# A change to a kernel

A Trainium2 kernel in raw Bass. Each change is traced through the code before it is run; then its result is given, and at the end why.

## The inputs

From the reference program:

~~~python
D_MODEL = 1024
BATCH = 1
SEQ = 256
DEPTH = 2
HEAD_DIM = 64
BLOCK_Q = 128
ROPE_THETA = 10000.0
LN_EPS = 1e-5
N_SB_HEADS = D_MODEL // (2 * HEAD_DIM)
N_DSA_HEADS = D_MODEL // (2 * HEAD_DIM)
N_IDX_HEADS = 4
IDX_DIM = 64
DSA_TOPK_MAX = 256
N_DIFF_HEADS = D_MODEL // (2 * HEAD_DIM)
DIFF_DIM = HEAD_DIM
D_FF = ((-(-8 * D_MODEL // 3)) + 255) // 256 * 256
SB_W = N_SB_HEADS * HEAD_DIM
DSA_W = N_DSA_HEADS * HEAD_DIM
EVEN_SPLITS = (SB_W, SB_W, SB_W, DSA_W, HEAD_DIM, HEAD_DIM, N_IDX_HEADS * IDX_DIM, IDX_DIM, N_IDX_HEADS)
EVEN_IN = sum(EVEN_SPLITS)
EVEN_OUT = SB_W + DSA_W
DIFF_W = N_DIFF_HEADS * 2 * DIFF_DIM
N_EVEN = (DEPTH + 1) // 2
N_ODD = DEPTH // 2
ALPHA = (2 * DEPTH) ** 0.25
BETA = (8 * DEPTH) ** -0.25
F32 = jnp.float32
DEPTH_2 = 1
N_META = 16
HGRN_HEADS = 8
HGRN_EXPAND = 128
HGRN_FDIM = HGRN_HEADS * HGRN_EXPAND
HGRN_VDIM = D_MODEL
HGRN_HEAD_V = HGRN_VDIM // HGRN_HEADS
CONV_DIM = D_MODEL
CONV_WIDTH = 3
D_FF_2 = 2816
FFN_CONV_WIDTH = 3
def setup_inputs(seed=0):
    out = dict(first_inputs(seed))
    for name, value in second_inputs(seed + 1).items():
        if name != "x":
            out[name + "_2"] = value
    return out
def setup_inputs(seed=0):
    import zlib
    import numpy as np
    out = dict(_drawn_inputs(seed))
    spreads = {}
    factors = {'lam_q1': 187.456,
     'lam_k1': 36.576,
     'lam_q2': 8.0,
     'lam_k2': 8.0,
     'subln_g': 8.0,
     'lb_param_2': 8.0,
     'attn_norm_w_2': 2.86,
     'hgrn_norm_w_2': 31.603,
     'ffn_norm_w_2': 13.736,
     'ffn_conv_b_2': 20.764,
     'final_norm_w_2': 21.499}
    for name, (base, spread) in spreads.items():
        noise = np.random.default_rng([zlib.crc32(name.encode()), seed]).standard_normal(out[name].shape)
        drawn = base * np.exp(spread * noise) if base else spread * noise
        out[name] = jnp.asarray(drawn.astype(out[name].dtype))
    for name, factor in factors.items():
        out[name] = (out[name] * factor).astype(out[name].dtype)
    return out
~~~

## The kernel

This version passes the check below. Parts that the changes do not touch are left out, as marked.

~~~python
from contextlib import ExitStack
import math
import numpy as np
import concourse.bass as bass
from concourse import mybir
ACT = mybir.ActivationFunctionType
ALU = mybir.AluOpType
AX = mybir.AxisListType
F32 = mybir.dt.float32
F32R = mybir.dt.float32r
I32 = mybir.dt.int32
U32 = mybir.dt.uint32
D = 1024
S = 256
M0 = 16
L2 = M0 + S
LC = L2 + 2
FF = 2816
KD = 8
KF = 22
ALPHA = 4.0 ** 0.25
LAMBDA_INIT = 0.8 - 0.6 * math.exp(-0.3)
EPS1 = 1e-5
EPS2 = 1e-6
NEG = -3.0e38
TOPK = 64
IDX_SCALE = 0.125
BIG = -1.0e30
MAGIC = 1.5 * 2.0 ** 23
TWO_PI = 2.0 * math.pi
# ... lines 31 to 33 left out
SET_EXP = "natural_log_exp_and_others"
SET_SILU = "silu_and_others"
SET_SIG = "sigmoid_and_others"
TOK = slice(M0, L2)
TILES = (slice(0, 128), slice(128, 384))
K_ID, K_INV, K_SGN, K_ONE, K_TRI, K_LM, K_OWN, K_MSB, K_MC, K_END = 0, 128, 129, 130, 162, 290, 370, 402, 530, 658
V_BM, V_LMG, V_LMB, V_LFG, V_LFB, V_SUB, V_HG, V_C = 0, 96, 112, 128, 144, 160, 161, 162
V_LB, V_AN, V_CW, V_FN, V_FCW, V_FCB, V_END = 170, 186, 194, 218, 226, 292, 314
FIRST_MODS = 8
BY_VECTOR = {18, 19, *range(22, 38), 46, 47}
MODS = [(0, ch, s) for s in range(4) for ch in (1, 0)] + [(0, ch, s) for ch in (2, 4, 3, 5) for s in range(4)]
MODS += [(1, ch, s) for ch in (1, 0, 2, 4, 3, 5) for s in range(4)]
def constants():
# ... lines 47 to 56 left out
    c[:, K_OWN:K_OWN + 32] = np.tile(np.eye(32), (4, 1))
# ... lines 58 to 62 left out
    def __init__(self, handle):
        self.handle, self.n, self.due = handle, 0, {0: 0.0}
def due(*marks):
    return max(counter.due[n] for counter, n in marks)
def cols(ap):
    n = 1
    for s in ap.shape[1:]:
        n *= s
    return n
def psum(ap):
    return "PSUM" in str(ap.space).upper()
def columns(*scalars):
    return sum(isinstance(s, bass.AP) for s in scalars)
class Engine:
    LAG, WAKE = 0.13, 0.0
    def __init__(self, engine, handle):
        self.e, self.done, self.clock, self.last, self.mark = engine, Counter(handle), 0.0, None, None
    def wait_ge(self, counter, n):
        if n > 0:
            self.e.wait_ge(counter.handle, n)
            if counter.due[n] + self.WAKE > self.clock:
                self.clock = counter.due[n] + self.WAKE
        return self
    def queued(self, instruction, length):
        self.last, self.mark = instruction, None
        self.clock += length
        return self
    def inc(self, counter=None):
        if self.mark is None:
            counter = counter or self.done
            counter.n += 1
            counter.due[counter.n] = self.clock + self.LAG
            self.last.then_inc(counter.handle, 1)
            self.mark = counter, counter.n
        assert counter is None or counter is self.mark[0]
        return self.mark
    def settle(self):
        return self.wait_ge(*self.inc())
class Tensor(Engine):
    LAG, WAKE = 0.17, 0.07
    def mm(self, out, lhsT, rhs, start, stop, pos=None):
        kw = {} if pos is None else {"tile_position": pos}
        length = cols(out) / 2400.0 + 0.0015 if rhs.dtype == F32R else max(cols(out), cols(lhsT)) / (1200.0 if lhsT.shape[0] == 64 else 600.0) + 0.003
        return self.queued(self.e.matmul(out, lhsT, rhs, start=start, stop=stop, skip_group_check=True, **kw), length if pos is None else max(length * cols(lhsT) / 128, 0.048))
    def tr(self, out, in_, ident):
        return self.queued(self.e.transpose(out, in_, ident), 0.115)
class Scalar(Engine):
    def act(self, out, in_, func, bias=0.0, scale=1.0, accum=None):
        kw = {} if accum is None else {"accum_out": accum}
        if func != ACT.Copy:
            kw["bias"] = bias
        length = (0.05 if psum(in_) else 0.09) + cols(in_) / 1200.0 + 0.093 * (columns(bias, scale) + (accum is not None))
        return self.queued(self.e.activation(out, in_, func, scale=scale, **kw), length)
    def table(self, name):
        self.clock += 1.28
        self.e.preload_act_table_set(name)
class Vector(Engine):
    RATE, FAST = 960.0, 1920.0
    def one(self, out, in_):
        return 0.07 + cols(out) / (self.RATE if psum(in_) else self.FAST)
    def copy(self, out, in_):
        return self.queued(self.e.tensor_copy(out, in_), self.one(out, in_))
    def memset(self, ap, value):
        return self.queued(self.e.memset(ap, value), 0.01 + cols(ap) / self.FAST)
    def tt(self, out, a, b, op):
        return self.queued(self.e.tensor_tensor(out, a, b, op), 0.07 + cols(out) / self.RATE)
    def ts(self, out, a, s1, op0, s2=None, op1=None):
        length = self.one(out, a) + 0.06 * columns(s1, s2)
        if s2 is None:
            return self.queued(self.e.tensor_scalar(out, a, s1, None, op0), length)
        return self.queued(self.e.tensor_scalar(out, a, s1, s2, op0, op1), length)
    def stt(self, out, a, s, b, op0, op1):
        return self.queued(self.e.scalar_tensor_tensor(out, a, s, b, op0, op1), 0.07 + cols(out) / self.RATE + 0.06 * columns(s))
    def red(self, out, in_, op, negate=False):
        return self.queued(self.e.tensor_reduce(out, in_, AX.X, op, negate=negate), 0.07 + cols(in_) / self.RATE)
    def recip(self, out, in_):
        return self.queued(self.e.reciprocal(out, in_), 0.07 + cols(out) / self.RATE)
    def max8(self, out, in_):
        return self.queued(self.e.max(out, in_), 0.07 + cols(in_) / self.RATE)
    def strike(self, out, best, in_, value):
        return self.queued(self.e.match_replace(out, best, in_, value), 0.07 + cols(in_) / self.RATE)
    def where(self, out, mask, data):
        return self.queued(self.e.copy_predicated(out, mask, data), 0.07 + cols(out) / self.RATE)
class Loader(Vector):
    RATE, FAST = 410.0, 1100.0
    end = 0.0
    def dma(self, out, in_, counter):
        Loader.end = max(Loader.end, self.clock + 0.9) + out.shape[0] * cols(out) * 4 / 360.0e3
        counter.n += 16
        counter.due[counter.n] = Loader.end + 0.95
        self.e.dma_start(out, in_).then_inc(counter.handle, 16)
        return counter, counter.n
    def causal(self, ap):
        return self.queued(self.e.affine_select(ap, ap, [[-1, 128]], ALU.is_ge, NEG, 0, 1), 0.3)
class Track:
    def __init__(self, bits):
        self.bits, self.at, self.over = bits, 0.0, False
    def go(self, now):
        while not self.over and self.at <= now:
            at = next(self.bits, "over")
            if at == "over":
                self.over = True
            elif at is None:
                return
            else:
                self.at = at
class Plan:
    def __init__(self):
        self.slots, self.halves = [], []
    def slot(self, w, n0, n, k0=0, k=KD):
        self.slots.append((w.rearrange("(k p) n -> p k n", p=128)[:, k0:k0 + k, n0:n0 + n], k, n))
        return len(self.slots) - 1
    def use(self, *pairs):
        self.halves += pairs
    def whole(self, *slots):
        for s in slots:
            self.use((s, 0), (s, 1))
    def together(self, *slots):
        self.use(*[(s, h) for h in (0, 1) for s in slots])
def plan_weights(D_):
    p = Plan()
    W = D_["w_in_even"][0]
# ... lines 185 to 193 left out
    def out_small(w, order):
        s = [p.slot(w, 256 * g, 256) for g in range(4)]
        a, b = order
        p.use(*[(s[g], h) for g in range(3) for h in (a, b)], (s[3], 0), (s[3], 1))
        return s
    def ffn(l):
        gate, up = [], []
        for s in range(KF // 2):
            gate.append(p.slot(D_["w_gate"][l], 256 * s, 256))
            up.append(p.slot(D_["w_up"][l], 256 * s, 256))
            p.together(gate[s], up[s])
        down = [[p.slot(D_["w_down"][l], 256 * j, 256, k0, k) for k0, k in ((0, 8), (8, 8), (16, 6))] for j in range(4)]
        for d in down:
            p.whole(*d)
        return gate, up, down
    p.even_out = out_small(D_["w_out_even"][0], (0, 1))
    p.ffn0 = ffn(0)
    W = D_["w_in_odd"][0]
# ... lines 212 to 217 left out
    W = D_["w_in_2"][0]
# ... lines 219 to 245 left out
RAW, UNITS = 3, 8
def allocate(nc, ctx):
    m = Memory()
    def sb(name, shape, dt=F32, c=ctx):
        return c.enter_context(nc.sbuf_tensor(name, shape, dt))[:]
# ... lines 251 to 256 left out
    m.CST = sb("CST", [128, K_MSB])
# ... lines 258 to 328 left out
    m.ps = [ctx.enter_context(nc.psum_tensor(f"ps{i}", [128, 512], F32))[:] for i in range(8)]
# ... lines 330 to 334 left out
def diag(ps):
    return ps.rearrange("p (b n) -> p b n", n=256)[:, :, 0:128]
def bc(ap, n):
    return ap.unsqueeze(1).to_broadcast([ap.shape[0], n, ap.shape[1]])
def pair(ap):
    return ap.rearrange("p (b n) -> p b n", b=2)
class Kernel:
    pass
def turn(k, idle=False):
    now = k.pe.clock
    for t in list(k.tracks):
        t.go(now)
        if t.over:
            k.tracks.remove(t)
    weights_ahead(k)
    needed = k.mods_queued < k.mods_soon
    if needed and k.quiet < 3 and not k.sums_first or idle and not k.summing and (needed or k.mods_queued not in BY_VECTOR):
        k.mods.go(now)
def pace(k, when):
    for _ in range(20000):
        at = when()
        if at is not None and at <= k.pe.clock:
            return
        before = k.pe.clock
        turn(k, True)
        if k.pe.clock == before:
            k.pe.clock += 0.05
    raise RuntimeError("the queues wait for each other")
def start(k, bits, first=False):
    t = Track(bits)
    k.tracks.insert(0 if first else len(k.tracks), t)
    return t
def free(k, *banks):
    return all(k.bank[b].n == k.uses[b] for b in banks)
def read_out(k, *banks):
    return due(*((k.bank[b], k.uses[b]) for b in banks))
def emptied(k, *banks):
    while not free(k, *banks):
        yield None
    yield read_out(k, *banks)
    if not free(k, *banks):
        yield from emptied(k, *banks)
def fill(k, *banks):
    assert free(k, *banks)
    for b in banks:
        k.pe.wait_ge(k.bank[b], k.uses[b])
        k.uses[b] += 1
def fill_next(k, *banks):
    pace(k, lambda: read_out(k, *banks) if free(k, *banks) else None)
    fill(k, *banks)
def step(k, slot):
    return 4 if k.plan.slots[slot][1] > 2 else 1
def load_slot(k):
    n = k.loads
    src, rows, width = k.plan.slots[n]
    r = n % RAW
    if n >= RAW:
        k.sp.wait_ge(*k.low[k.plan.last_half[n - RAW]])
    k.sp.dma(k.m.raw[r][:, 0:rows * width].rearrange("p (k n) -> p k n", k=rows), src, k.raw_in[r])
    k.loads += 1
def half_parts(k, n):
    m = k.m
    slot, h = k.plan.halves[n]
    _, rows, width = k.plan.slots[slot]
    k0 = h * step(k, slot)
    kk = min(rows, k0 + step(k, slot)) - k0
    return m.raw[slot % RAW][:, k0 * width:(k0 + kk) * width], m.hi[n % UNITS][:, 0:kk * width], m.lo[n % UNITS][:, 0:kk * width]
def split_high(k):
    n = len(k.high)
    slot, _ = k.plan.halves[n]
    raw, hi, _ = half_parts(k, n)
    k.act.wait_ge(k.raw_in[slot % RAW], 16 * (slot // RAW + 1))
    if n >= UNITS:
        k.act.wait_ge(*k.multiplied[n - UNITS])
    k.high[n] = k.act.act(hi, raw, ACT.Copy).inc()
def split_low(k):
    n = len(k.low)
    raw, hi, lo = half_parts(k, n)
    k.low[n] = k.dve.wait_ge(*k.high[n]).tt(lo, raw, hi.bitcast(F32), ALU.subtract).inc()
def weights_ahead(k):
# ... lines 415 to 418 left out
    while len(k.low) < len(k.high) and due(k.high[len(k.low)]) <= max(now, k.dve.clock) + 0.1:
        split_low(k)
    while len(k.high) < len(plan.halves):
        n = len(k.high)
# ... lines 423 to 430 left out
        if k.quiet and n - k.begun >= 4 - k.quiet:
            return
        split_high(k)
def spare(k):
    while len(k.low) - k.begun < (3, 3, 2, 1)[2 if k.hold and not k.quiet else k.quiet]:
        yield None
def half_of(k, slot, h):
    n = k.plan.number[slot, h]
    pace(k, lambda: due(k.high[n], k.low[n]) if n in k.low else None)
    k.begun = max(k.begun, n + 1)
    _, rows, width = k.plan.slots[slot]
    kk = min(rows, (h + 1) * step(k, slot)) - h * step(k, slot)
    view = lambda a: a[n % UNITS][:, 0:kk * width].rearrange("p (k n) -> p k n", k=kk)
    return n, view(k.m.hi), view(k.m.lo)
def multiply(k, jobs, ks, x, x0, xs, x_low, first, last, fresh=False, spent=(0, 1), read=None):
    pe = k.pe
    for n, i in enumerate(ks):
        pace(k, lambda: due(x_low[x0 + i]) if x_low[x0 + i] else None)
        if fresh:
            pe.wait_ge(*x_low[x0 + i])
# ... lines 451 to 472 left out
def blocks(k, banks, slot, xs, fresh=False):
    m = k.m
    n = xs.stop - xs.start
    shared = len(banks) == 1
    fill_next(k, *banks)
    jobs = [(m.ps[banks[0]][:, i * n:i * n + n] if shared else m.ps[banks[i]][:, 0:n], slot, slice(i * 128, i * 128 + 128), i == 0 or not shared) for i in range(2)]
    return multiply(k, jobs, range(KD), (m.hH, m.hL), 0, xs, k.h_low, True, True, fresh)
def rows(k, b, slot):
# ... lines 481 to 488 left out
                pe.wait_ge(*k.high[number])
            pe.mm(o, m.hH[:, i, xs], hi[:, i % 4, :], i == 0 and r == 0, False)
            pe.mm(o, m.hL[:, i, xs], hi[:, i % 4, :], False, False)
            if r == 0 and i % 4 == 0:
                pe.wait_ge(*k.low[number])
            pe.mm(o, m.hH[:, i, xs], lo[:, i % 4, :], False, i == KD - 1)
            turn(k)
        if i % 4 == 3:
            k.multiplied[number] = pe.inc()
    return pe.inc()
def keep_clock(k, n):
    ones = k.m.ones.rearrange("p a n -> p (a n)")
    for _ in range(n):
        k.pe.mm(k.m.ps[0][:, 0:256], ones[:, 0:128], ones[:, 0:256], True, True)
def begin(k):
    pe, act, dve, pool, sp, m, D_ = k.pe, k.act, k.dve, k.pool, k.sp, k.m, k.D
    RV = m.RV
    vec = lambda a: a.rearrange("l (r p) -> (l r) p", p=128)
    k.rows_in = k.meta_in = k.rope_tables = None
    rows_ = [(2, 16 * i, vec(D_[n])) for i, n in enumerate(("ln_mix_g", "ln_mix_b", "ln_ffn_g", "ln_ffn_b"))]
    rows_ += [(2, 64, D_["subln_g"]), (2, 65, D_["hgrn_norm_w_2"])]
    rows_ += [(3, 0, vec(D_["lb_param_2"])), (3, 16, vec(D_["attn_norm_w_2"])),
              (3, 24, D_["conv_w_2"].rearrange("o l (r p) -> (o l r) p", p=128)), (3, 48, vec(D_["ffn_norm_w_2"]))]
    rows_ += [(4, 0, D_["ffn_conv_w_2"].rearrange("o l (r p) -> (o l r) p", p=128)), (4, 66, vec(D_["ffn_conv_b_2"]))]
    rows_ += [(5, i, D_[n]) for i, n in enumerate(("lam_q1", "lam_k1", "lam_q2", "lam_k2"))]
    c_in = k.act_dma.dma(RV[0:8, 0, :], vec(D_["c"]), k.into["c"])
    ident_in = k.act_dma.dma(m.CST[:, 0:K_TRI], D_["cst"][:, 0:K_TRI], k.into["ident"])
    bm_in = k.act_dma.dma(RV[0:96, 1, :], vec(D_["b_mod"]), k.into["bm"])
    k.first_loads = list("mmxwwmmwwmmwwmmww")
    load_first(k)
    x_in = sp.dma(m.XR, D_["x"].rearrange("b (t p) d -> p (b t) d", p=128), k.into["x"])
    k.first_loads.pop(0)
    load_first(k)
    sp.dma(m.CST[:, K_TRI:K_MSB], D_["cst"][:, K_TRI:K_MSB], k.into["cst"])
    cst_in = sp.dma(m.MSK, D_["cst"][:, K_MSB:K_END], k.into["cst"])
    ident = m.CST[:, K_ID:K_ID + 128]
    dve.memset(m.ones[:, 0, :], 1.0 / D)
    dve.memset(m.ones[:, 1, :], 1.0 / 512)
    dve.memset(m.ones[:, 2, :], 1.0 / 128)
    dve.memset(m.ones[:, 3, :], -1.0)
    dve.memset(m.eps[:, 0:1], EPS1)
    k.ones_done = dve.memset(m.eps[:, 1:2], EPS2).inc()
    act.table(SET_SILU)
    fill(k, 4, 5, 6)
    pe.wait_ge(*k.ones_done)
    keep_clock(k, 1)
    c_turned = pe.wait_ge(*c_in).wait_ge(*ident_in).tr(m.ps[4][:, 0:8], RV[0:8, 0, :], ident[0:8, 0:8]).inc()
    silu = act.wait_ge(*c_turned).act(m.ST[:, 0:8], m.ps[4][:, 0:8], ACT.Silu).inc()
    k.silu_c = dve.wait_ge(*silu).copy(m.SC32, m.ST[:, 0:8].unsqueeze(2).to_broadcast([128, KD, 32])).inc()
    keep_clock(k, 3)
    bm_turned = pe.wait_ge(*bm_in).tr(m.ps[5][:, 0:96], RV[0:96, 1, :], ident[0:96, 0:96]).inc()
    bm = dve.wait_ge(*bm_turned).copy(m.V[:, 0:96], m.ps[5][:, 0:96]).inc()
    keep_clock(k, 5)
    dve.settle()
    for l in range(2):
        for ch in (1, 4):
            v = m.V[:, l * 48 + ch * 8:l * 48 + ch * 8 + 16]
            dve.ts(v, v, 1.0, ALU.add)
    k.b_mod = dve.inc()
    def late_loads():
        while 3 not in k.mod_loaded:
            yield None
        yield due(k.mod_loaded[3])
        pos_in = pool.wait_ge(*k.mod_loaded[3]).dma(m.PI, D_["positions"].to_broadcast([128, S]), k.into["pos"])
        start(k, rope_tables(pos_in))
        while 5 not in k.mod_loaded:
            yield None
        yield due(k.mod_loaded[5])
        k.meta_in = pool.wait_ge(*k.mod_loaded[5]).dma(m.MTR, D_["meta_tokens_2"], k.into["meta"])
        for g, r, src in rows_:
            rows_in = pool.dma(RV[r:r + src.shape[0], g, 0:src.shape[1]], src, k.into["rows"])
        k.rows_in = rows_in
    def rope_tables(pos_in):
        ang, turns, r = m.ANG
        inv, sgn = m.CST[:, K_INV:K_INV + 1], m.CST[:, K_SGN:K_SGN + 1]
        sine = None
        yield due(pos_in)
        dve.wait_ge(*pos_in).wait_ge(*ident_in).copy(ang, m.PI).settle().ts(ang, ang, inv, ALU.mult)
        for out, turn_ in ((m.SIN, 0.0), (m.COS, 0.25)):
            yield dve.clock
# ... lines 569 to 575 left out
            yield dve.clock
            dve.settle().stt(r, turns, -C2, r, ALU.mult, ALU.add).settle().stt(r, turns, -C3, r, ALU.mult, ALU.add)
            yield dve.clock
            dve.settle().ts(r, r, turn_ * TWO_PI, ALU.add, 3.1415925, ALU.min)
            angle = dve.settle().ts(r, r, -3.1415925, ALU.max).inc()
            yield due(angle)
            sine = act.wait_ge(*angle).act(out, r, ACT.Sin, scale=sgn if out is m.SIN else 1.0).inc()
        k.rope_tables = sine
    pace(k, lambda: due(x_in))
    pace(k, lambda: 0.0 if MODS[1] in k.mod else None)
    pe.wait_ge(*x_in)
    k.x_cols = [None] * KD
    def transpose(j2, b):
        for i in range(2):
            for t in range(2):
                at = i * S + t * 128
                pe.tr(m.ps[b][:, at:at + 128], m.XR[:, t, (2 * j2 + i) * 128:(2 * j2 + i + 1) * 128], ident)
        return pe.inc()
    def x_columns(j2, b):
        turned = transpose(j2, b)
        k.x_cols[2 * j2] = k.x_cols[2 * j2 + 1] = act.wait_ge(*turned).act(m.LT[:, 512 * j2:512 * j2 + 512], m.ps[b], ACT.Copy).inc(k.bank[b])
        return turned
    pe.wait_ge(*silu)
    x_columns(0, 4)
    modulated(k, 0)
    modulated(k, 1)
    pe.wait_ge(*bm)
    x_columns(1, 5)
    x_columns(2, 6)
    fill(k, 4)
    turned = x_columns(3, 4)
    turn(k)
    def centred():
        yield k.pe.clock + 40.0
        mean = m.ST[:, 56:58]
        dve.wait_ge(*x_in).red(mean, m.XR, ALU.add).settle().ts(mean, mean, 1.0 / D, ALU.mult).settle()
        dve.wait_ge(*turned)
        for t in range(2):
            less = dve.ts(m.XR[:, t, :], m.XR[:, t, :], mean[:, t:t + 1], ALU.subtract).inc()
        while not k.q:
            yield None
        for j2 in range(4):
            b = 4 + j2 % 2
            yield from emptied(k, b)
            fill(k, b)
            pe.wait_ge(*less)
            columns_ = transpose(j2, b)
            yield due(columns_)
            X = m.XA[:, 2 * j2:2 * j2 + 2, M0:]
            k.x[2 * j2] = k.x[2 * j2 + 1] = act.wait_ge(*columns_).act(X, pair(m.ps[b]), ACT.Copy, scale=ALPHA).inc(k.bank[b])
    k.q = {}
    start(k, late_loads())
    start(k, centred())
    def masks():
        yield due(cst_in)
        dve.wait_ge(*cst_in).copy(m.idR, ident).copy(m.msbR, m.MSK[:, 0:128])
        k.masks = dve.copy(m.mcR, m.MSK[:, 128:256]).inc()
    start(k, masks())
def vectors(k, lane):
    pe, act, dve, m = k.pe, k.act, k.dve, k.m
    ident = m.CST[:, K_ID:K_ID + 128]
    b0, b1 = 4 + 2 * lane, 5 + 2 * lane
    p0, p1 = m.ps[b0], m.ps[b1]
    while k.rows_in is None:
        yield None
    yield due(k.rows_in, k.meta_in)
    yield from emptied(k, b0, b1)
    fill(k, b0, b1)
    pe.wait_ge(*k.rows_in)
    for g, n, at in ((2, 66, V_LMG), (3, 56, V_LB), (4, 88, V_FCW)):
        pe.tr(p0[:, at:at + n], m.RV[0:n, g, :], ident[0:n, 0:n])
    rows_turned = pe.tr(p0[0:64, 320:324], m.RV[0:4, 5, 0:64], ident[0:4, 0:4]).inc()
    pe.wait_ge(*k.meta_in)
    for j in range(KD):
        pe.tr(p1[:, j * M0:(j + 1) * M0], m.MTR[:, j * 128:(j + 1) * 128], ident[0:M0, 0:M0])
    meta_turned = pe.inc()
    yield due(meta_turned)
# ... lines 653 to 679 left out
def load_mod(k):
    n = k.mod_loads
    l, ch, s = MODS[n]
    src = k.D["w_mod"][l].rearrange("(k p) n -> p k n", p=128)
    if n < FIRST_MODS:
        src = src[:, :, ch * D + s * 256:ch * D + s * 256 + 256]
    else:
# ... lines 687 to 689 left out
    if n >= len(k.m.MW):
        k.sp.wait_ge(*k.mod_sums[n - 2 if n >= FIRST_MODS else b])
    k.mod_loaded[n] = k.sp.dma(k.m.MW[b].rearrange("p (k n) -> p k n", k=src.shape[1]), src, k.mod_in[b])
    k.mod_loads += 1
def modulation(k):
    def bank_of(n):
        while MODS[n] not in k.mod:
            yield None
        yield due(k.mod[MODS[n]])
    for n, (l, ch, s) in enumerate(MODS):
        b = n if n < len(k.m.MW) else n % 2
        yield due(k.mod_loaded[n], k.silu_c)
        if n < FIRST_MODS:
            if n > 1:
                yield from bank_of(n - 2)
            first_mod(k, n, b)
            start(k, quarter_chunk(k, n), True)
            continue
        if s % 2 == 0:
            yield from bank_of(n - 1)
        if n in BY_VECTOR:
            yield from vector_mod(k, n, b)
        else:
            tensor_mod(k, n, b)
            if s % 2:
                yield from half_chunk(k, n, k.mod_sums[n])
        k.mods_queued += 1
def load_first(k):
    while k.first_loads:
        n = k.mod_loads if k.first_loads[0] == "m" else k.loads
        if k.first_loads[0] == "m" and (n < len(k.m.MW) or n % 2 in k.mod_sums):
            load_mod(k)
        elif k.first_loads[0] == "w" and (n < RAW or k.plan.last_half[n - RAW] in k.low):
            load_slot(k)
        else:
            return
        k.first_loads.pop(0)
def more_mods(k):
    if k.mod_loads < len(MODS):
        load_mod(k)
def first_mod(k, n, b):
    pe, m = k.pe, k.m
    ps = m.ps[(3, 7)[n % 2]]
    pe.wait_ge(*k.mod_loaded[n])
    if n == 0:
        pe.wait_ge(*k.silu_c)
    elif n > 1:
        pe.wait_ge(*k.mod[MODS[n - 2]])
    for i in range(4):
        for g in range(4):
            c = g // 2 * 4 + i
            at = 256 * c + g % 2 * 128
            pe.mm(ps[32 * g:32 * g + 32, 0:128], m.SC32[:, c, :], m.MW[b][:, at:at + 128], i == 0, i == 3, pos=(0, 32 * g))
    k.mod_sums[n] = pe.inc()
    if n < 2:
        keep_clock(k, 2 - n)
    if k.first_loads:
        load_first(k)
    elif n >= FIRST_MODS - 2:
        more_mods(k)
    k.mods_queued += 1
def quarter_chunk(k, n):
    pe, dve, m = k.pe, k.dve, k.m
    l, ch, s = MODS[n]
    ps, at = m.ps[(3, 7)[n % 2]], 128 * (n % 2)
    yield due(k.mod_sums[n])
    row = dve.wait_ge(*k.mod_sums[n]).copy(m.MR[:, at:at + 128], ps[:, 0:128]).inc()
    yield due(row)
    k.turned = pe.wait_ge(*row).tr(ps[:, 128:256], m.MR[:, at:at + 128], m.CST[:, K_ID:K_ID + 128]).inc()
    yield due(k.turned)
    c0 = l * 48 + ch * 8 + 2 * s
    dve.wait_ge(*k.turned)
    if n == 0:
        dve.wait_ge(*k.b_mod)
    mod = m.MOD[:, c0:c0 + 2]
    dve.red(mod, ps[:, 128:256].rearrange("p (h j n) -> p j h n", j=2, n=32)[:, :, :, 0], ALU.add)
    k.mod[l, ch, s] = dve.settle().tt(mod, mod, m.V[:, V_BM + c0:V_BM + c0 + 2], ALU.add).inc()
def tensor_mod(k, n, b):
    pe, m = k.pe, k.m
    s = MODS[n][2]
    pe.wait_ge(*k.mod_loaded[n])
    if s % 2 == 0:
        pe.wait_ge(*k.mod[MODS[n - 1]])
    for i in range(4):
        for g in range(4):
            at = 512 * i + 128 * g
            pe.mm(m.ps[3][32 * g:32 * g + 32, 0:128], m.SC32[:, s % 2 * 4 + i, :], m.MW[b][:, at:at + 128], s % 2 == i == 0, s % 2 == 1 and i == 3, pos=(0, 32 * g))
    k.mod_sums[n] = pe.inc()
    more_mods(k)
def vector_mod(k, n, b):
    pe, dve, m = k.pe, k.dve, k.m
    l, ch, s = MODS[n]
    dve.wait_ge(*k.mod_loaded[n])
    for i in range(4):
        c = s % 2 * 4 + i
        w, by = m.MW[b][:, 512 * i:512 * i + 512], m.SC32[:, c, 0:1]
        if c == 0:
            dve.wait_ge(*k.turned).ts(m.MR, w, by, ALU.mult)
        else:
            dve.settle().stt(m.MR, w, by, m.MR, ALU.mult, ALU.add)
        if i == 3:
            k.mod_sums[n] = dve.inc()
        yield dve.clock - 0.5
        yield from spare(k)
    more_mods(k)
    if s % 2:
        yield due(k.mod_sums[n])
        pe.wait_ge(*k.mod_sums[n])
        for g in range(4):
            sums = pe.mm(m.ps[3][32 * g:32 * g + 32, 0:128], m.CST[:, K_ONE:K_ONE + 32], m.MR[:, 128 * g:128 * g + 128], True, True, pos=(0, 32 * g)).inc()
        yield from half_chunk(k, n, sums)
def half_chunk(k, n, sums):
    pe, dve, m = k.pe, k.dve, k.m
    l, ch, s = MODS[n]
    yield due(sums)
    row = dve.wait_ge(*sums).copy(m.MR[:, 0:128], m.ps[3][:, 0:128]).inc()
    yield due(row)
    k.turned = pe.wait_ge(*row).tr(m.ps[3][:, 128:256], m.MR[:, 0:128], m.CST[:, K_ID:K_ID + 128]).inc()
    yield due(k.turned)
    c0 = l * 48 + ch * 8 + s // 2 * 4
    k.mod[l, ch, s] = dve.wait_ge(*k.turned).tt(m.MOD[:, c0:c0 + 4], m.ps[3][:, 128:256:32], m.V[:, V_BM + c0:V_BM + c0 + 4], ALU.add).inc()
def mod_columns(k, l, ch, j=0, n=8):
    c0 = l * 48 + ch * 8 + j
    return k.m.MOD[:, c0:c0 + n]
def modulated(k, j):
    act, dve, m = k.act, k.dve, k.m
    t = m.LT[:, 256 * j:256 * j + 256]
    scale, shift = (0, 1, j // 2), (0, 0, j // 2)
    pace(k, lambda: due(k.mod[scale], k.mod[shift]) if scale in k.mod and shift in k.mod else None)
    x = dve.wait_ge(*k.x_cols[j]).wait_ge(*k.mod[scale]).wait_ge(*k.mod[shift]).ts(t, t, mod_columns(k, 0, 1, j, 1), ALU.mult, mod_columns(k, 0, 0, j, 1), ALU.add).inc()
    hi = act.wait_ge(*x).act(m.hH[:, j, TOK], t, ACT.Copy).inc()
    k.h_low[j] = dve.wait_ge(*hi).tt(m.hL[:, j, TOK], t, m.hH[:, j, TOK].bitcast(F32), ALU.subtract).inc()
def even(k):
    m, P = k.m, k.plan
    h = (m.hH, m.hL)
    k.rope_jobs, k.roped = [], {}
    banks = (0, 1, 2, 4, 5, 6)
    widths = (128, 128, 128, 68) + (128,) * 8
    y = [None] * 6
    for s in range(4):
        if s > 0:
            modulated(k, 2 * s)
            modulated(k, 2 * s + 1)
        jobs = []
        for i, w in enumerate(widths):
            bank, n, wide = banks[i // 2], i % 2, i >= 4
            at = 128 * (i - 4 * wide)
            jobs.append((m.ps[bank][0:w, n * S:n * S + S], P.even_first[s][wide], slice(at, at + w), n == 0))
        if s == 0:
            fill_next(k, 0, 1)
            keep_clock(k, 1)
            multiply(k, jobs[:4], (0, 1), h, 0, TOK, k.h_low, True, False, True)
            fill_next(k, *banks[2:])
            multiply(k, jobs[4:], (0, 1), h, 0, TOK, k.h_low, True, False)
        elif s < 3:
            multiply(k, jobs, (0, 1), h, 2 * s, TOK, k.h_low, False, False, True)
        else:
            y[0] = y[1] = multiply(k, jobs[:4], (0, 1), h, 2 * s, TOK, k.h_low, False, True, True)
            start(k, keys(k, y[:2]))
            y[2:] = [multiply(k, jobs[4:], (0, 1), h, 2 * s, TOK, k.h_low, False, True)] * 4
    pace(k, lambda: due(k.rope_tables) if k.rope_tables else None)
    k.mods_soon = 8
    k.act.table(SET_EXP)
    k.k_, k.v, k.scored, k.chosen = {}, {}, None, None
    start(k, ropes(k, 4))
    start(k, index(k))
    start(k, by_act(k, y[3], 4, m.QS[:, 2:4, :], 0.125, k.q, 1))
    start(k, by_dve(k, y[5], 6, m.KS[:, 2:4, :], k.k_, 1))
    start(k, by_act(k, y[2], 2, m.QS[:, 0:2, :], 0.125, k.q, 0))
    start(k, by_dve(k, y[4], 5, m.KS[:, 0:2, :], k.k_, 0))
    start(k, vectors(k, 1))
    jobs = [lambda k, lane, c=c: stick(k, lane, c) for c in range(4)] + [lambda k, lane, c=c: dsa(k, lane, c) for c in range(4)]
    for i in range(2):
        start(k, lane_of(k, i, jobs))
    rest = P.even_rest
    start(k, by_dve(k, rows(k, 2, rest[0]), 2, m.VS[:, :, 0:256], k.v, 0))
    k.mods_soon = 10
    start(k, by_act(k, rows(k, 1, rest[1]), 1, m.VS[:, :, 256:512], 1.0, k.v, 1))
    k.mods_soon = 14
    for i, b in enumerate((0, 2)):
        if i:
            k.mods_soon = 18
        k.rope_jobs.append((blocks(k, (b,), rest[2 + i], TOK), b, m.RD[:, 4 + 2 * i:6 + 2 * i, :], 0.125, 2 + i))
def by_act(k, y, b, out, scale, result, key):
    yield due(y)
    result[key] = k.act.wait_ge(*y).act(out, pair(k.m.ps[b]), ACT.Copy, scale=scale).inc(k.bank[b])
def by_dve(k, y, b, out, result, key):
    yield due(y)
    result[key] = k.dve.wait_ge(*y).copy(out, pair(k.m.ps[b])).inc(k.bank[b])
def lane_of(k, i, jobs):
    while jobs:
        yield from jobs.pop(0)(k, i)
def keys(k, y):
    pe, act, dve, m = k.pe, k.act, k.dve, k.m
# ... lines 884 to 898 left out
    pe.wait_ge(*below)
    for i, (n, at) in enumerate(((64, 0), (4, 128))):
        for r in range(2):
            pe.tr(ps[:, at + r * n:at + r * n + n], low[i][64:64 + n, r * 128:r * 128 + 128], m.CST[64:64 + n, K_ID + 64:K_ID + 64 + n])
    turned = pe.inc()
    yield due(turned)
    dve.wait_ge(*turned).copy(m.VD, ps[:, 0:128].rearrange("p (r n) -> p r n", r=2))
    k.v_dsa = dve.ts(m.WIX, ps[:, 128:136].rearrange("p (r n) -> p r n", r=2), 0.5, ALU.mult).inc(k.bank[0])
def ropes(k, n):
# ... lines 908 to 910 left out
    for i in range(n):
# ... lines 912 to 927 left out
        yield due(swapped)
        dve.settle().wait_ge(*swapped).wait_ge(*k.rope_tables).tt(out, out, bc(m.COS, 2), ALU.mult)
        dve.tt(pair(tmp), pair(tmp), bc(m.SIN, 2), ALU.mult)
        done = dve.settle().tt(out, out, pair(tmp), ALU.add).inc()
        k.roped[key] = done
def index(k):
    pe, act, dve, pool, m = k.pe, k.act, k.dve, k.pool, k.m
    while 1 not in k.roped or k.vectors is None:
        yield None
    yield due(k.roped[1])
    yield from emptied(k, 4, 5, 6, 7)
    pe.wait_ge(*k.roped[1])
    logits, relu = [None] * 4, [None] * 4
    for hd in range(4):
        pb, ps = hd % 2 * 64, m.ps[4 + hd]
        qi, ki = m.RD[pb:pb + 64, 1 + hd // 2, :], m.RD[pb:pb + 64, 3, :]
        fill(k, 4 + hd)
        pe.mm(ps[:, 0:128], qi[:, 0:128], ki[:, 0:128], True, True)
        logits[hd] = pe.mm(ps[:, 128:384], qi[:, 128:256], ki, False, True).inc()
# ... lines 947 to 950 left out
    for hd in range(4):
        yield due(relu[hd])
        dve.wait_ge(*relu[hd])
        if hd:
            dve.settle()
        for n, sl in enumerate(TILES):
            r, w = m.t4[hd][:, sl], m.WIX[:, n, hd:hd + 1]
            if hd == 0:
# ... lines 959 to 968 left out
    for r in range(TOPK // 8):
        out = m.CUR[r % 2]
        for n, sl in enumerate(TILES):
            dve.max8(m.M8[:, n, :], cur[:, sl])
        dve.settle()
        for n, sl in enumerate(TILES):
            dve.strike(out[:, sl], m.M8[:, n, :], cur[:, sl], NEG)
        cur = out
# ... lines 977 to 980 left out
def stick(k, lane, c):
    pe, act, dve, m = k.pe, k.act, k.dve, k.m
    tri, none = m.CST[:, K_TRI:K_TRI + 128], m.ones[:, 3, :]
    b0, b1 = banks = (4 + 2 * lane, 5 + 2 * lane)
    while c // 2 not in k.q or c // 2 not in k.k_ or k.scored is None:
        yield None
    yield due(k.q[c // 2], k.k_[c // 2])
    yield from emptied(k, b0, b1)
    scores, soft, plus, sums, weights = ([None] * 2 for _ in range(5))
    ps = [m.ps[b] for b in banks]
    a, o = (m.t4[2 * lane][:, 0:384], m.t4[2 * lane + 1][:, 0:384]), (m.l4[2 * lane][:, 0:384], m.l4[2 * lane + 1][:, 0:384])
    pe.wait_ge(*k.q[c // 2]).wait_ge(*k.k_[c // 2]).wait_ge(*k.masks)
    act.wait_ge(*k.scored)
    fill(k, b0, b1)
    for i in range(2):
        p = slice(64 * i, 64 * i + 64)
# ... lines 997 to 1017 left out
    pe.wait_ge(*weights[1]).wait_ge(*k.v[c // 2])
    for r, (ks, qs) in enumerate(((slice(0, 256), slice(0, 256)), (slice(256, 384), slice(128, 256)))):
        for i in range(2):
            v = m.VS[:, r, 64 * (2 * c + i):64 * (2 * c + i) + 64]
            pe.mm(ps[0][64 * i:64 * i + 64, qs], v, a[i][:, ks], r == 0, r == 1)
    yield from heads_out(k, b0, c, pe.inc())
def heads_out(k, b, c, out):
    act, dve, m = k.act, k.dve, k.m
    while k.vectors is None or k.x[KD - 1] is None:
        yield None
    yield due(out)
    hi = act.wait_ge(*out).wait_ge(*k.vectors).wait_ge(*k.x[KD - 1]).act(m.oH[:, c, :], m.ps[b][:, 0:S], ACT.Copy).inc()
    yield due(hi)
    k.o_low[c] = dve.wait_ge(*hi).tt(m.oL[:, c, :], m.ps[b][:, 0:S], m.oH[:, c, :].bitcast(F32), ALU.subtract).inc(k.bank[b])
def dsa(k, lane, c):
    pe, act, dve, m = k.pe, k.act, k.dve, k.m
    ident = m.CST[:, K_ID:K_ID + 128]
    b0, b1 = banks = (4 + 2 * lane, 5 + 2 * lane)
    while 2 + c // 2 not in k.roped or k.chosen is None:
        yield None
    yield due(k.roped[2 + c // 2], k.chosen)
    yield from emptied(k, b0, b1)
    ps = [m.ps[b] for b in banks]
    s, pt = (m.t4[2 * lane], m.t4[2 * lane + 1]), (m.l4[2 * lane], m.l4[2 * lane + 1])
    scores, sums, scaled, turned, weights = ([None] * 2 for _ in range(5))
    st = m.ST[:, 16 + 8 * lane:24 + 8 * lane]
    pe.wait_ge(*k.roped[2 + c // 2]).wait_ge(*k.v_dsa).wait_ge(*k.chosen).wait_ge(*k.masks)
    fill(k, b0, b1)
    for i in range(2):
        p = slice(64 * i, 64 * i + 64)
# ... lines 1048 to 1052 left out
    for i in range(2):
        yield due(scores[i])
        dve.wait_ge(*scores[i])
        for n, sl in enumerate(TILES):
            most = dve.red(st[:, 2 * i + n:2 * i + n + 1], ps[i][:, sl], ALU.max, negate=True).inc()
        yield due(most)
# ... lines 1059 to 1072 left out
        turned[i] = pe.inc()
# ... lines 1074 to 1150 left out
    ident = m.CST[:, K_ID:K_ID + 128]
    j = h // 2
    b = 4 + lane
    while (0, j) not in k.roped or (1, j) not in k.roped or not k.normed:
# ... lines 1155 to 1193 left out
    turned = pe.inc()
    while j not in k.v:
# ... lines 1196 to 1222 left out
    turned = pe.inc()
# ... lines 1224 to 1227 left out
def layer_norm(k, where, l, chunk, g, b, to=None, x=None, freed=None, early=True):
    pe, act, dve, pool, m = k.pe, k.act, k.dve, k.pool, k.m
    LT = [m.LT[:, 256 * i:256 * i + 256] for i in range(9)]
# ... lines 1231 to 1239 left out
    T = lambda i: m.T[:, i, TOK]
    X = lambda i: m.XA[:, i, TOK]
# ... lines 1242 to 1246 left out
    def maps():
# ... lines 1248 to 1253 left out
        else:
# ... lines 1255 to 1257 left out
            yield due(k.mod[l2, ch, 3], k.vectors)
            dve.wait_ge(*k.mod[l2, ch, 3]).wait_ge(*k.vectors)
            dve.tt(hs, g, mod_columns(k, l2, ch + 1), ALU.mult)
            dve.tt(hb, b, mod_columns(k, l2, ch + 1), ALU.mult)
# ... lines 1262 to 1301 left out
    while (l, chunk, 3) not in k.mod:
        yield None
    dve.wait_ge(*k.mod[l, chunk, 3])
    if to is None:
        dve.memset(k.mean_row[:, 0:M0], 0.0)
        dve.memset(k.rstd_row[:, 0:M0], 1.0)
    def residual(j):
        bank, c0 = where[j]
        last = where[j + 1:j + 2] != [(bank, S)]
        td[j] = dve.wait_ge(*k.y[j]).wait_ge(*k.x[j]).stt(T(j), m.ps[bank][:, c0:c0 + S], gate[:, j:j + 1], X(j), ALU.mult, ALU.add).inc(k.bank[bank] if last else None)
    def arrived(j):
        while j not in k.y:
            yield None
        yield due(k.y[j])
    def square(j):
        squared[j] = act.wait_ge(*td[j]).act(sq[j], T(j), ACT.Square).inc()
# ... lines 1318 to 1356 left out
    def less_mean(*blocks_):
        for i in blocks_:
            e[i] = dve.tt(T(i), T(i), ms, ALU.subtract).inc()
# ... lines 1360 to 1367 left out
    while early and None in k.x_low[0:4]:
# ... lines 1369 to 1371 left out
    while early and None in k.x_low:
# ... lines 1373 to 1424 left out
FRESH = (2, 4, 5, 0)
def fresh(k, slots):
    m = k.m
    fill_next(k, *FRESH)
    jobs = [(m.ps[FRESH[2 * i + n]][:, 0:S + 2], slot, slice(n * 128, n * 128 + 128), True) for i, slot in enumerate(slots) for n in range(2)]
    return multiply(k, jobs, range(KD), (m.hH, m.hL), 0, slice(M0 - 2, L2), k.x_low, True, True, True, (0, 1), k.x_read)
# ... lines 1431 to 1454 left out
    before = k.mods_soon
# ... lines 1456 to 1466 left out
def gated(k, s, banks, y):
# ... lines 1468 to 1486 left out
    if s == 0:
# ... lines 1488 to 1490 left out
        yield due(silu)
        dve.wait_ge(*silu)
        for n in range(2):
            u = dve.stt(half[n], f[2 + n], c[2 + n], half[n], ALU.add, ALU.mult).inc()
    else:
        silu = act.act(sg, m.ps[banks[0]], ACT.Silu).inc(k.bank[banks[0]])
        yield due(silu)
        u = dve.wait_ge(*silu).tt(sg, sg, m.ps[banks[1]], ALU.mult).inc(k.bank[banks[1]])
    yield due(u)
    uh, ul = m.uH[:, 2 * s:2 * s + 2, :], m.uL[:, 2 * s:2 * s + 2, :]
# ... lines 1501 to 1514 left out
        sq, X = m.T[:, j, 0:n], m.XA[:, j, n0:]
# ... lines 1516 to 1552 left out
def hybrid(k):
# ... lines 1554 to 1562 left out
    def forget(j, b, y):
        while k.mean is None:
            yield None
        yield due(y, k.mean)
        f, c = parts(j)
        dve.wait_ge(*y).wait_ge(*k.mean).copy(c, m.ps[b][:, L2:LC]).settle()
        products[j] = dve.stt(f, k.mean_row, c[:, 0:1], m.ps[b][:, 0:L2], ALU.mult, ALU.add).inc(k.bank[b])
    def gates():
        while None in k.h_low or None in products:
# ... lines 1572 to 1588 left out
    VC = m.LT[0:M0, 704:1728]
    ident = m.CST[:, K_ID:K_ID + 128]
# ... lines 1591 to 1601 left out
        turned = pe.tr(p2[0:M0, 256:384], m.T[:, j, 256:272], ident).inc()
# ... lines 1603 to 1606 left out
    def query(j, b, y):
        while None in k.f:
            yield None
        yield due(y)
        if j == 0:
            act.table(SET_SILU)
        k.q[j] = act.wait_ge(*y).act(m.Q[:, j, 14:], m.ps[b][:, 0:L2 - 14], ACT.Silu).inc(k.bank[b])
        if j == KD - 1:
            act.table(SET_EXP)
    order = iter([(0, 2), (1, 4)] * 2 + [(0, 3), (1, 2)] * 14)
    def project(slot, n0, evacuate, s, fresh=False):
        banks = next(order)
        y = blocks(k, banks, slot, slice(n0, L2), fresh)
        for i in range(2):
            start(k, evacuate(2 * s + i, banks[i], y))
# ... lines 1622 to 1640 left out
    def cgate(j, b, y):
        yield due(y)
        while j >= 4 and conv[j - 4] is None:
            yield None
        act.wait_ge(*y)
        if j >= 4:
            act.wait_ge(*conv[j - 4])
        gated_[j] = act.act(m.S2[j % 4][:, 0:260], m.ps[b][:, 0:260], ACT.Copy).inc(k.bank[b])
    def xconv(j, b, y):
        while gated_[j] is None:
            yield None
        yield due(y, gated_[j])
        c, Y = m.S2[j % 4][:, 0:260], m.YB[:, j, :]
        cx = dve.wait_ge(*gated_[j]).wait_ge(*y).tt(c, c, m.ps[b][:, 0:260], ALU.mult).inc(k.bank[b])
        yield due(cx)
        tap = act.wait_ge(*cx).act(Y, c[:, 0:258], ACT.Copy, scale=col(V_CW, j)).inc()
        yield due(tap)
        dve.wait_ge(*tap).stt(Y, c[:, 1:259], col(V_CW + 8, j), Y, ALU.mult, ALU.add)
        conv[j] = dve.settle().stt(Y, c[:, 2:260], col(V_CW + 16, j), Y, ALU.mult, ALU.add).inc()
    def bgate(j, b, y):
        while conv[j] is None:
            yield None
        yield due(y, conv[j])
        Y = m.YB[:, j, :]
        yb[j] = dve.wait_ge(*y).wait_ge(*conv[j]).tt(Y, Y, m.ps[b][:, 0:258], ALU.mult).inc(k.bank[b])
# ... lines 1666 to 1668 left out
    OT = m.T[:, :, 14:]
# ... lines 1670 to 1672 left out
        while None in yb or not all(t.over for t in lanes):
# ... lines 1674 to 1686 left out
        while None in ya:
# ... lines 1688 to 1710 left out
        both = dve.settle().tt(r, r, OT[:, j, :], ALU.add).inc()
# ... lines 1712 to 1722 left out
def recur(k, lane, VC):
    pe, act, dve, m = k.pe, k.act, k.dve, k.m
    ident = m.CST[:, K_ID:K_ID + 128]
    hs = slice(4 * lane, 4 * lane + 4)
    Q, K, F, W = m.Q[:, hs, :], m.K[:, hs, :], m.F[:, hs, :], m.W[lane]
    X = (m.LT[:, 1856:2400], m.LB[:, 0:544])[lane].rearrange("p (h n) -> p h n", h=4)
    CC = m.LT[0:M0, 1728 + 64 * lane:1792 + 64 * lane].rearrange("p (h n) -> p h n", h=4)
    SQ = [m.LB[:, at:at + 258] for at in (544 + 516 * lane, 802 + 516 * lane)]
    A = m.T[:, 4 * lane, 0:256].rearrange("p (g n) -> p g n", g=8)
# ... lines 1732 to 1734 left out
    while None in k.q[hs] or None in k.k_[hs] or k.v[4 * lane] is None:
# ... lines 1736 to 1847 left out
    for h in range(4):
        j = 4 * lane + h
        V = m.VAB[:, :, j * 128:j * 128 + 128]
# ... lines 1851 to 1874 left out
def hybrid_out(k):
# ... lines 1876 to 1882 left out
    def residual(j, b, y):
        yield due(y)
        X = m.XA[:, j, 14:]
        k.x_new[j] = dve.wait_ge(*y).wait_ge(*k.x[j]).tt(X, X, m.ps[b][:, xs], ALU.add).inc(k.bank[b])
# ... lines 1887 to 1903 left out
def ffn2(k):
    pe, act, dve, sp, m, D_, P = k.pe, k.act, k.dve, k.sp, k.m, k.D, k.plan
    fnw_in = sp.wait_ge(*k.out2).dma(m.FNW, D_["final_norm_w_2"].rearrange("(o n) -> o n", o=1).to_broadcast([128, D]), k.into["fnw"])
    HR = m.T.rearrange("p j n -> p (j n)")[:, 0:2 * D].rearrange("p (r n) -> p r n", r=2)
    residual = {}
    def by_rows():
        while None in k.h_low:
# ... lines 1911 to 1922 left out
    def convolved(s, banks, y):
# ... lines 1924 to 1958 left out
        yield due(conv)
        silu = act.wait_ge(*conv).act(c, c, ACT.Silu).inc()
        yield due(silu)
        dve.wait_ge(*silu)
        if s == 0:
            dve.tt(pair(c), pair(c), bc(r[:, 2:S + 2], 2), ALU.mult).settle()
# ... lines 1965 to 1988 left out
    bank = {(0, 0): 3, (0, 512): 4, (1, 0): 5, (1, 512): 6, (1, 768): 7}
# ... lines 1990 to 2011 left out
    for r in range(2):
# ... lines 2013 to 2029 left out
        by_dve = dve.wait_ge(*scale).ts(rows_[:, 0:768], rows_[:, 0:768], rstd, ALU.mult).inc()
        stored = sp.wait_ge(*by_dve).wait_ge(*by_act).dma(k.out[0, r * 128:r * 128 + 128, :], rows_, k.stored)
    sp.wait_ge(*stored)
def program(nc, args, out):
    with ExitStack() as ctx:
# ... lines 2035 to 2037 left out
        sem = lambda name: ctx.enter_context(nc.semaphore(name))
        k.pe, k.act, k.dve = Tensor(nc.tensor, sem("pe_done")), Scalar(nc.scalar, sem("act_done")), Vector(nc.vector, sem("dve_done"))
        k.pool, k.sp = Loader(nc.gpsimd, sem("pool_done")), Loader(nc.sync, None)
        k.act_dma = Loader(nc.scalar, None)
        k.raw_in = [Counter(sem(f"raw{i}_in")) for i in range(RAW)]
        k.mod_in = [Counter(sem(f"mod{i}_in")) for i in range(6)]
        k.into = {n: Counter(sem(n + "_in")) for n in ("c", "ident", "cst", "bm", "x", "rows", "pos", "meta", "fnw")}
        k.stored = Counter(sem("stored"))
        k.bank, k.uses = [Counter(sem(f"bank{i}_read")) for i in range(8)], [0] * 8
# ... lines 2047 to 2049 left out
        k.mod_loaded, k.mod_sums, k.mod, k.vectors, k.normed = {}, {}, {}, None, []
        k.x, k.h_low, k.o_low = ([None] * KD for _ in range(3))
        Loader.end = 0.0
        P = k.plan
# ... lines 2054 to 2057 left out
        def norm(where, l, chunk, at_g, at_b, *rest, **more):
            k.y = {}
            return layer_norm(k, where, l, chunk, g(at_g, l), g(at_b, l), *rest, **more)
# ... lines 2061 to 2080 left out
_INS = ['x', 'c', 'positions', 'w_mod', 'b_mod', 'w_in_even', 'w_out_even', 'w_in_odd', 'lam_q1', 'lam_k1', 'lam_q2', 'lam_k2',
# ... lines 2082 to 2084 left out
_OUTS = [((1, 256, 1024), 'float32')]
def kernel(**inputs):
# ... lines 2087 to 2095 left out
    for name in _INS + ["cst"]:
        a = arrays[f"in_{name}_dram"]
        args[name] = nc.dram_tensor(f"in_{name}_dram", a.shape, _mybir.dt.from_np(a.dtype), kind="ExternalInput").ap()
    shape, dtype = _OUTS[0]
    out = nc.dram_tensor("out_0_dram", shape, _mybir.dt.from_np(_np.dtype(dtype)), kind="ExternalOutput").ap()
# ... lines 2101 to 2104 left out
~~~

## The check

Each version is built for the chip and then run in the instruction-level simulator with its race detector on. The run must end, and the outputs must be finite and agree with the reference within bounds. A version can fail by a data race, a semaphore race, a deadlock, NaN or inf, wrong values, a read of memory that it has not written, or a refusal by the build. The simulator fills memory that was never written with NaN and refuses most reads of bytes that still belong to an earlier tile.

## Change 1, to the kernel above

~~~diff
--- before.py
+++ after.py
@@ -504,7 +504,7 @@
     pe, act, dve, pool, sp, m, D_ = k.pe, k.act, k.dve, k.pool, k.sp, k.m, k.D
     RV = m.RV
     vec = lambda a: a.rearrange("l (r p) -> (l r) p", p=128)
-    k.rows_in = k.meta_in = k.rope_tables = None
+    k.rows_in = k.meta_in = k.rope_tables = k.b_mod = None
     rows_ = [(2, 16 * i, vec(D_[n])) for i, n in enumerate(("ln_mix_g", "ln_mix_b", "ln_ffn_g", "ln_ffn_b"))]
     rows_ += [(2, 64, D_["subln_g"]), (2, 65, D_["hgrn_norm_w_2"])]
     rows_ += [(3, 0, vec(D_["lb_param_2"])), (3, 16, vec(D_["attn_norm_w_2"])),
@@ -512,7 +512,7 @@
     rows_ += [(4, 0, D_["ffn_conv_w_2"].rearrange("o l (r p) -> (o l r) p", p=128)), (4, 66, vec(D_["ffn_conv_b_2"]))]
     rows_ += [(5, i, D_[n]) for i, n in enumerate(("lam_q1", "lam_k1", "lam_q2", "lam_k2"))]
     c_in = k.act_dma.dma(RV[0:8, 0, :], vec(D_["c"]), k.into["c"])
-    ident_in = k.act_dma.dma(m.CST[:, 0:K_TRI], D_["cst"][:, 0:K_TRI], k.into["ident"])
+    ident_in = sp.dma(m.CST[:, 0:K_TRI], D_["cst"][:, 0:K_TRI], k.into["ident"])
     bm_in = k.act_dma.dma(RV[0:96, 1, :], vec(D_["b_mod"]), k.into["bm"])
     k.first_loads = list("mmxwwmmwwmmwwmmww")
     load_first(k)
@@ -536,9 +536,9 @@
     silu = act.wait_ge(*c_turned).act(m.ST[:, 0:8], m.ps[4][:, 0:8], ACT.Silu).inc()
     k.silu_c = dve.wait_ge(*silu).copy(m.SC32, m.ST[:, 0:8].unsqueeze(2).to_broadcast([128, KD, 32])).inc()
     keep_clock(k, 3)
+    pace(k, lambda: 0.0 if 0 in k.mod_sums else None)
     bm_turned = pe.wait_ge(*bm_in).tr(m.ps[5][:, 0:96], RV[0:96, 1, :], ident[0:96, 0:96]).inc()
     bm = dve.wait_ge(*bm_turned).copy(m.V[:, 0:96], m.ps[5][:, 0:96]).inc()
-    keep_clock(k, 5)
     dve.settle()
     for l in range(2):
         for ch in (1, 4):
@@ -591,19 +591,18 @@
                 at = i * S + t * 128
                 pe.tr(m.ps[b][:, at:at + 128], m.XR[:, t, (2 * j2 + i) * 128:(2 * j2 + i + 1) * 128], ident)
         return pe.inc()
-    def x_columns(j2, b):
-        turned = transpose(j2, b)
+    def x_columns(j2, b, turned):
         k.x_cols[2 * j2] = k.x_cols[2 * j2 + 1] = act.wait_ge(*turned).act(m.LT[:, 512 * j2:512 * j2 + 512], m.ps[b], ACT.Copy).inc(k.bank[b])
-        return turned
-    pe.wait_ge(*silu)
-    x_columns(0, 4)
-    modulated(k, 0)
-    modulated(k, 1)
-    pe.wait_ge(*bm)
-    x_columns(1, 5)
-    x_columns(2, 6)
-    fill(k, 4)
-    turned = x_columns(3, 4)
+    fill(k, 2)
+    pe.wait_ge(*silu).wait_ge(*bm)
+    turned = [transpose(j2, b) for j2, b in enumerate((4, 5, 6, 2))]
+    x_columns(0, 4, turned[0])
+    split_high(k)
+    modulated(k, 0, split_low)
+    modulated(k, 1, split_high)
+    for j2, b in ((1, 5), (2, 6), (3, 2)):
+        x_columns(j2, b, turned[j2])
+    turned = turned[3]
     turn(k)
     def centred():
         yield k.pe.clock + 40.0
@@ -705,6 +704,8 @@
             first_mod(k, n, b)
             start(k, quarter_chunk(k, n), True)
             continue
+        if n == FIRST_MODS:
+            yield from bank_of(n - 2)
         if s % 2 == 0:
             yield from bank_of(n - 1)
         if n in BY_VECTOR:
@@ -753,6 +754,8 @@
     l, ch, s = MODS[n]
     ps, at = m.ps[(3, 7)[n % 2]], 128 * (n % 2)
     yield due(k.mod_sums[n])
+    while k.b_mod is None:
+        yield None
     row = dve.wait_ge(*k.mod_sums[n]).copy(m.MR[:, at:at + 128], ps[:, 0:128]).inc()
     yield due(row)
     k.turned = pe.wait_ge(*row).tr(ps[:, 128:256], m.MR[:, at:at + 128], m.CST[:, K_ID:K_ID + 128]).inc()
@@ -770,6 +773,8 @@
     pe.wait_ge(*k.mod_loaded[n])
     if s % 2 == 0:
         pe.wait_ge(*k.mod[MODS[n - 1]])
+    if n == FIRST_MODS:
+        pe.wait_ge(*k.mod[MODS[n - 2]])
     for i in range(4):
         for g in range(4):
             at = 512 * i + 128 * g
@@ -811,13 +816,15 @@
 def mod_columns(k, l, ch, j=0, n=8):
     c0 = l * 48 + ch * 8 + j
     return k.m.MOD[:, c0:c0 + n]
-def modulated(k, j):
+def modulated(k, j, between=None):
     act, dve, m = k.act, k.dve, k.m
     t = m.LT[:, 256 * j:256 * j + 256]
     scale, shift = (0, 1, j // 2), (0, 0, j // 2)
     pace(k, lambda: due(k.mod[scale], k.mod[shift]) if scale in k.mod and shift in k.mod else None)
     x = dve.wait_ge(*k.x_cols[j]).wait_ge(*k.mod[scale]).wait_ge(*k.mod[shift]).ts(t, t, mod_columns(k, 0, 1, j, 1), ALU.mult, mod_columns(k, 0, 0, j, 1), ALU.add).inc()
     hi = act.wait_ge(*x).act(m.hH[:, j, TOK], t, ACT.Copy).inc()
+    if between:
+        between(k)
     k.h_low[j] = dve.wait_ge(*hi).tt(m.hL[:, j, TOK], t, m.hH[:, j, TOK].bitcast(F32), ALU.subtract).inc()
 def even(k):
     m, P = k.m, k.plan
~~~

### Trace

1. The diff, hunk by hunk.
 - `k.b_mod` starts as None.
 - The `ident` load into `CST[:, 0:K_TRI]` moves from the scalar queue to the sync queue, same counter.
 - A `pace` on `0 in k.mod_sums` comes before `bm_turned`; `keep_clock(k, 5)` (bank 0) goes.
 - The four x transposes are queued together into banks 4, 5, 6, 2, replacing 4, 5, 6, 4; `fill(k, 2)` replaces the second `fill(k, 4)`. Explicit `split_high`, `split_low`, `split_high` are put among the copies.
 - Modulation 8 also waits for modulation 6, on the host side and on PE.
 - `quarter_chunk` yields until `k.b_mod` is set.
 - `modulated` gains a hook `between`.

2. The `ident` load. `ident_in = sp.dma(...)` is the first sync DMA and has no wait before it. Its counter gets one increment of 16. PE waits with `wait_ge(*ident_in)` before `c_turned`, the first reader. The later load writes `CST[:, K_TRI:K_MSB]`, columns from 162, disjoint from 0 to 161. Can `masks` read `ident` on the vector engine too early? That engine earlier waited `silu`, ACT waited `c_turned`, and PE waited `ident_in`. The chain stands whichever queue starts the DMA; the Trainium skill's DMA page says the full count of 16 means all the data landed.

3. The new `pace`. Can it spin for ever? `modulation` for n = 0 yields `due(k.mod_loaded[0], k.silu_c)`. `load_first` has queued loads 0 and 1 (the list begins "mm"), and `k.silu_c` is assigned three lines earlier. `first_mod` then sets `k.mod_sums[0]`, and the lambda returns 0.0. The initial `quiet`, `summing` and `mods_soon` are in left-out lines of `program`; the printed `pace` on `MODS[1]`, present before, needs the same turn condition to pass. On PE the order becomes modulation 0 sums, then the b_mod transpose. The first waits only for a sync DMA with no wait ahead of it and for `silu_c`, both already queued, so no cycle forms.

4. The hold in `quarter_chunk`. If track 0 is advanced before `k.b_mod` is set, it reaches `while k.b_mod is None: yield None`, and `go` returns. If load 1 is due, `first_mod(1)` also queues, into bank 7. Trip n = 2 first yields `due(k.mod_loaded[2], k.silu_c)` and then goes through `bank_of(0)`. After `bm`, `dve.settle()` and the four adds, `k.b_mod = dve.inc()` is set, and both tracks go during the paces that follow, for `x_in` and for `MODS[1]`. Does quarter 1, inserted ahead of quarter 0, read V without a wait on `k.b_mod`? Its `dve.settle()` before the final `tt` waits for a vector count taken after those adds on the same in-order queue. That orders the V bytes. `k.turned` may be replaced by the other track's later mark; this only strengthens the wait, since the row copy that the later transpose needs is already queued.

5. Bank accounting. `fill(k, 4, 5, 6)` sets uses to 1 each. `fill(k, 2)` asserts 0 == 0 and sets uses[2] to 1. The four `x_columns` calls raise banks 4, 5, 6 and 2 to 1. In `even`, `fill_next(k, *banks[2:])` covers 2, 4, 5, 6: each has n = 1 and uses = 1, so PE waits for 1 and takes the second use. Bank 4 now has one use instead of two, and its counter one increment instead of two, so they agree. Banks 0 and 1 stay at 0, as before; bank 0 holds only PE's clock keepers.

6. Overwrites in those banks. Bank 4 held the turned c read by `silu`, bank 5 the turned b_mod read by `bm`. `pe.wait_ge(*silu).wait_ge(*bm)` precedes all sixteen transposes. Bank 6 and bank 2 had no earlier reader. While ACT reads bank 4, PE writes 5, 6 and 2. The skill's PSUM page makes a collision a matter of one bank and quadrant; these are different banks, and each ACT copy waits for its own `turned[j2]`. `pe.wait_ge(*x_in)` still comes before the transposes.

7. Names. `turned` becomes a list and then `turned[3]`, a counter and number pair. `centred` is defined after that and does `dve.wait_ge(*turned)` before writing XR in place. Mark 3 is on the last transpose, and matmuls complete in program order, so every XR read is covered.

8. The hand-called splits. Can `split_low` look up a missing `k.high[n]`? The prior state has len(low) ≤ len(high) = h. `split_high` makes it h + 1. In `modulated(k, 0, split_low)` a looping `pace` might let `weights_ahead` take the low first. The pace needs `MODS[0]` and `MODS[1]` due by the PE clock. Both were queued before the transposes, which add 16 × 0.115 = 1.84 to that clock after the x wait; each vector mark is due about 0.4 after its queueing point. So the pace most likely returns at once, and split high h, low h, high h + 1 follow. Much vector work queued ahead could delay this, and the guard lines of `weights_ahead` are left out, so this is a residual doubt rather than a fault.

9. Are the raw bytes there? `split_high` waits `raw_in[slot % RAW]` for 16·(slot//RAW + 1). `load_first` after the x load queues slots 0 and 1, then modulations 2 and 3 (six `mod_in` counters, presumably six buffers), then slot 2. With slots of two k-blocks (the plan lines are left out) h is probably 0, by the modelled arrival of the first weight after x. The waits at slot 0 are then satisfied by an independent DMA. `n >= UNITS` is not reached. Unit 0 and unit 1 have no prior reader in `multiplied`.

10. Queue cycles. ACT: copy 0, high 0, hi(0), hi(1), high 1, copies 1 to 3. Vector: ts(0), low 0, hL(0), ts(1), hL(1). ts(0) waits copy 0; hi(0) waits ts(0); low 0 waits high 0, which stands ahead of hi(0); hL(0) waits hi(0). Each wait points to something earlier in the other queue. LT columns 0 to 511 are written by copy 0, and 512 onwards by the later copies, so `ts` in place meets no other write.

11. Modulation 8. `MODS[8]` is (0, 2, 0), not in `BY_VECTOR`, and uses bank 3. Quarter 6 also reads bank 3. `bank_of(6)` ensures that the key exists before `pe.wait_ge(*k.mod[MODS[n - 2]])`, so there is no lookup error. The wait orders the vector read before the bank's reuse. Quarter 6 advances independently of modulation 8, so it cannot wait on it.

12. Weighing. The riskiest new access is bank 2's x transpose followed by the projection; `pe.wait_ge(k.bank[b], k.uses[b])` in `fill` closes it with value 1. The second risk, the hand-called splits against `weights_ahead`, leans on clocks but comes out ordered. No fault was met, so a pass is the forecast.

Verdict before the run: it passes the check (chance of passing: 88 in 100).

### Result

The version passed the check. It also gave the right result on a Trainium2 chip.

## Why change 1 passed

A near version failed with a data race:

~~~text
PsumBankConflict: PSUM bank conflict (core 0): PE WRITE(ps3) and the earlier DVE READ(ps3) both use PSUM bank 3, partitions 0-31, and nothing orders them: the earlier instruction is DVE instruction #76 and engine PE is only synchronized with DVE instructions through #75.
Prior Instruction I-712 : DVE TensorReduce wait:S[pe_done]>=26 out=[dt.float32@MOD_set+14:[[96, 128], [1, 2]]] in=[dt.float32@ps3_set+128:[[512, 128], [32, 2], [64, 2]]] op=AluOpType.add axis=AxisListType.X negate=False  update:S[dve_done]++1
[cut]
~~~

From that version to this one:

~~~diff
--- before.py
+++ after.py
@@ -599,8 +599,6 @@
     x_columns(0, 4, turned[0])
     split_high(k)
-    modulated(k, 0)
-    modulated(k, 1)
-    split_low(k)
-    split_high(k)
+    modulated(k, 0, split_low)
+    modulated(k, 1, split_high)
     for j2, b in ((1, 5), (2, 6), (3, 2)):
         x_columns(j2, b, turned[j2])
@@ -707,4 +705,6 @@
             start(k, quarter_chunk(k, n), True)
             continue
+        if n == FIRST_MODS:
+            yield from bank_of(n - 2)
         if s % 2 == 0:
             yield from bank_of(n - 1)
@@ -774,4 +774,6 @@
     if s % 2 == 0:
         pe.wait_ge(*k.mod[MODS[n - 1]])
+    if n == FIRST_MODS:
+        pe.wait_ge(*k.mod[MODS[n - 2]])
     for i in range(4):
         for g in range(4):
@@ -815,5 +817,5 @@
     c0 = l * 48 + ch * 8 + j
     return k.m.MOD[:, c0:c0 + n]
-def modulated(k, j):
+def modulated(k, j, between=None):
     act, dve, m = k.act, k.dve, k.m
     t = m.LT[:, 256 * j:256 * j + 256]
@@ -822,4 +824,6 @@
     x = dve.wait_ge(*k.x_cols[j]).wait_ge(*k.mod[scale]).wait_ge(*k.mod[shift]).ts(t, t, mod_columns(k, 0, 1, j, 1), ALU.mult, mod_columns(k, 0, 0, j, 1), ALU.add).inc()
     hi = act.wait_ge(*x).act(m.hH[:, j, TOK], t, ACT.Copy).inc()
+    if between:
+        between(k)
     k.h_low[j] = dve.wait_ge(*hi).tt(m.hL[:, j, TOK], t, m.hH[:, j, TOK].bitcast(F32), ALU.subtract).inc()
 def even(k):
~~~

It holds because modulation 8's write to bank 3 now waits for quarter 6's read of that bank. `MODS[8]` is (0, 2, 0) and goes to `tensor_mod`, which writes `m.ps[3]`. Its older wait, `k.mod[MODS[n - 1]]`, covers modulation 7, whose bank is 7.

The near version had only that wait. The message's reader writes `MOD_set+14`; c0 = 0 + 1·8 + 2·3 = 14 is `MODS[6]` = (0, 1, 3), so the reader is the `red` in `quarter_chunk` for modulation 6. PE was synchronized through DVE #75, and that read is #76. The writer is not named in the printed part; it is likely modulation 8.

`start(k, quarter_chunk(k, n), True)` puts quarter 7 ahead of quarter 6, so 7's last vector instruction can be queued before 6's `red`; a wait on 7 then says nothing about 6. The kernel before the change had the same single wait. Only its queue order, 6 before 7, likely protected it.

Now `yield from bank_of(n - 2)` makes the mark exist, and `pe.wait_ge(*k.mod[MODS[n - 2]])` orders the write after the read on any order. The rule, no two engines unordered in one bank and quadrant, comes from the message and the skill's PSUM page.

The trace in hindsight. The forecast was right. Step 11 decided it: it found that bank 3 is shared by quarter 6 and modulation 8 and that the new PE wait orders them. Step 12 nevertheless ranked bank 2's transposes as the riskiest access.

Step 3 miscounts: `k.silu_c` is assigned two lines before the new `pace`, with only `keep_clock(k, 3)` between, not three. Its argument does not depend on the count.

Step 8 rested on modelled clocks and the left-out guard of `weights_ahead`; its "Both were queued before the transposes" is not assured by the printed lines, since the `pace` tests only `MODS[1]`. Step 9 guessed h = 0 and the slot shapes. The successful build settles step 8's doubt that `split_low` might look up a missing `k.high[n]`; it does not show which h was met.

To carry over. When tracks that share PSUM banks in alternation are re-timed, check that a bank's next writer waits on that bank's own last reader, because a wait on the other bank's later-numbered reader holds only while the queue order happens to match.
